# A change to a kernel

A Trainium2 kernel in Tile for eight cores. Each change is traced through the code before it is run; then its result is given, and at the end why.

## The inputs

From the reference program:

~~~python
D_MODEL = 1024
BATCH = 1
SEQ = 512
DEPTH = 1
HEAD_DIM = 64
A_Q_HEADS = 6
A_KV_HEADS = 2
A_GROUPS = A_Q_HEADS // A_KV_HEADS
B_Q_HEADS = 6
B_KV_HEADS = 2
B_GROUPS = B_Q_HEADS // B_KV_HEADS
M_HEADS = 4
N_MEM = 256
GRID_W = 64
Q_BLOCK = 128
WINDOW = 128
ROPE_THETA = 10000.0
N_BRANCHES = 3
N_EXPERTS = 32
TOP_K = 4
D_EXPERT = D_MODEL
SWIGLU_ALPHA = 1.702
SWIGLU_LIMIT = 7.0
MOE_BLOCK = 128
EPS = 1e-6
A_Q = A_Q_HEADS * HEAD_DIM
A_KV = A_KV_HEADS * HEAD_DIM
B_Q = B_Q_HEADS * HEAD_DIM
B_KV = B_KV_HEADS * HEAD_DIM
M_Q = M_HEADS * HEAD_DIM
GATE_W = N_BRANCHES * D_MODEL
IN_WIDTH = A_Q + 2 * A_KV + B_Q + 2 * B_KV + M_Q + GATE_W
kernel_name = "hybrid_gated_gqa_window_memory_moe_encoder"
_drawn_inputs = setup_float32
def setup_float32(seed: int = 0) -> dict:
    key = jax.random.key(0)
    ks = jax.random.split(key, 24)
    f32 = jnp.float32
    w = lambda k, shape, fan_in: jax.random.normal(k, shape, f32) * fan_in ** -0.5
    gain = lambda k, shape: 1.0 + 0.02 * jax.random.normal(k, shape, f32)
    small = lambda k, shape, sc: sc * jax.random.normal(k, shape, f32)
    L = DEPTH
    return {
        "x": jax.random.normal(ks[0], (BATCH, SEQ, D_MODEL), f32),
        "mem": jax.random.normal(ks[1], (BATCH, N_MEM, D_MODEL), f32),
        "norm_mix": gain(ks[2], (L, D_MODEL)),
        "w_in": w(ks[3], (L, D_MODEL, IN_WIDTH), D_MODEL),
        "q_norm_a": gain(ks[4], (L, HEAD_DIM)),
        "k_norm_a": gain(ks[5], (L, HEAD_DIM)),
        "sink_b": small(ks[6], (L, B_Q_HEADS), 0.5),
        "norm_mem": gain(ks[7], (L, D_MODEL)),
        "w_mem_kv": w(ks[8], (L, D_MODEL, 2 * M_Q), D_MODEL),
        "w_branch_a": w(ks[9], (L, A_Q, D_MODEL), A_Q),
        "w_branch_b": w(ks[10], (L, B_Q, D_MODEL), B_Q),
        "w_branch_m": w(ks[11], (L, M_Q, D_MODEL), M_Q),
        "w_out": w(ks[12], (L, D_MODEL, D_MODEL), D_MODEL),
        "norm_ffn": gain(ks[13], (L, D_MODEL)),
        "w_router": w(ks[14], (L, D_MODEL, N_EXPERTS), D_MODEL),
        "b_router": small(ks[15], (L, N_EXPERTS), 0.01),
        "w_gate_up": w(ks[16], (L, N_EXPERTS, D_MODEL, 2 * D_EXPERT), D_MODEL),
        "b_gate_up": small(ks[17], (L, N_EXPERTS, 2 * D_EXPERT), 0.02),
        "w_down": w(ks[18], (L, N_EXPERTS, D_EXPERT, D_MODEL), D_EXPERT),
        "b_down": small(ks[19], (L, N_EXPERTS, D_MODEL), 0.02),
        "norm_final": gain(ks[20], (D_MODEL,)),
    }
def setup_float32(seed=0):
    import zlib
    import numpy as np
    out = dict(_drawn_inputs(seed))
    spreads = {}
    factors = {'norm_mix': 3.018,
     'q_norm_a': 6.422,
     'k_norm_a': 7.023,
     'sink_b': 61.576,
     'norm_mem': 5.471,
     'b_gate_up': 18.361,
     'b_down': 21.312,
     'norm_final': 8.678,
     'norm_ffn': 4.428,
     'b_router': 6.634}
    for name, (base, spread) in spreads.items():
        noise = np.random.default_rng([zlib.crc32(name.encode()), seed]).standard_normal(out[name].shape)
        drawn = base * np.exp(spread * noise) if base else spread * noise
        out[name] = __import__('jax').numpy.asarray(drawn.astype(out[name].dtype))
    for name, factor in factors.items():
        out[name] = (out[name] * factor).astype(out[name].dtype)
    return out
def setup_inputs():
    return {k: jnp.asarray(v).astype(jnp.bfloat16) for k, v in setup_float32(0).items()}
~~~

## The kernel

This version passes the check below. Parts that the changes do not touch are left out, as marked.

~~~python
import numpy as np
import ml_dtypes
import concourse.bass as bass
from concourse import mybir
BF = mybir.dt.bfloat16
H16 = mybir.dt.float16
F32 = mybir.dt.float32
AF = mybir.ActivationFunctionType
OP = mybir.AluOpType
AX = mybir.AxisListType
GROUPS = [list(range(8))]
EPS = 1e-6
C = 104
def input_shard_spec():
    c8 = ("core_a", "core_b", "hbm")
    return {
        "x": (None, c8, None),
        "w_gate_up": (None, c8, None, None),
        "b_gate_up": (None, c8, None),
        "w_down": (None, c8, None, None),
        "b_down": (None, c8, None),
        "w_mem_kv": (None, None, c8),
    }
def _tables():
    s = np.arange(512)
    rows, cols = s // 64, s % 64
    def tab(pos, d):
        inv = np.float32(10000.0) ** (-np.arange(0, d, 2, dtype=np.float32) / np.float32(d))
        ang = pos.astype(np.float32)[:, None] * inv[None, :].astype(np.float32)
        c, sn = np.cos(ang), np.sin(ang)
        return np.concatenate([c, c], 1), np.concatenate([-sn, sn], 1)
# ... lines 32 to 38 left out
    win = np.where(np.abs(s[:, None] - s[None, :]) <= 128, 0.0, -240000.0)
    win = win.astype(ml_dtypes.bfloat16).reshape(8, 64, 512)
# ... lines 41 to 50 left out
    iota = np.tile(np.arange(128, dtype=np.float32), (128, 1))
    e2 = ((p[:, None] % 64) == (p[None, :] % 64)).astype(np.float32)
# ... lines 53 to 57 left out
def kernel(tc, ins, outs):
# ... lines 59 to 62 left out
    win_d = nc.inline_tensor(win_np, name="wintab")
# ... lines 64 to 67 left out
    pid_sp = nc.sync.partition_id()
    pid_dve = nc.vector.partition_id()
    def order(b, a, sync=False):
        cls = mybir.DependencyClass.Sync if sync else mybir.DependencyClass.NoSync
        raw = lambda v: v if isinstance(v, mybir.Instruction) else v.ins
        tc.add_manual_dep(raw(b), raw(a).name,
                          mybir.DependencyInfo(cls, mybir.DependencyReason.DATA), reason="order")
    def last_ins():
        return nc.cur_bb.bb.instructions[-1]
    bulk_log = []
    DEPTH = 4
    def bulk(out, in_, free=False):
        ins_ = nc.sync.dma_start(out=out, in_=in_)
        if not free and len(bulk_log) >= DEPTH:
            order(ins_, bulk_log[-DEPTH], sync=True)
        bulk_log.append(ins_)
        return ins_
    with tc.sbuf_pool(name="wp", bufs=10) as wp, tc.sbuf_pool(name="cst", bufs=1) as cp, \
            tc.psum_pool(name="ps", bufs=8) as pp:
        ta_cm = tc.sbuf_pool(name="ta", bufs=1)
        tp = ta_cm.__enter__()
        ap = tp
        def bank(shape, dt=F32):
            return pp.tile(shape, dt, name="bk", tag="bk")
        def wtile():
            return wp.tile([128, 4096], BF, name="w", tag="w")
        warm = cp.tile([128, 1], F32, name="warm")
        nc.vector.memset(warm[:], 0.0)
        x2 = cp.tile([128, 512], BF, name="x2")
        for h in range(2):
            nc.sync.dma_start(out=x2[h * 64:(h + 1) * 64, :], in_=x[:, h * 512:(h + 1) * 512])
        h1 = cp.tile([128, 256], H16, name="h1")
        nc.sync.dma_start(out=h1[:], in_=h1_d[:, :])
        ident, e2 = h1[:, 0:128], h1[:, 128:256]
        wkv_t = wtile()
        wkv = wkv_t[:].rearrange("p (k c) -> p k c", k=8)
        def load_wkv(k4, b):
            nc.sync.dma_start(out=wkv[:, k4 * 4:k4 * 4 + 4, b * 256:(b + 1) * 256],
                              in_=w_in[k4 * 512:(k4 + 1) * 512, 384 + b * 640:640 + b * 640]
                              .rearrange("(k p) c -> p k c", p=128))
        load_wkv(0, 0)
        gmix = ap.tile([128, 512], BF, name="gmix")
        for h in range(2):
            nc.sync.dma_start(out=gmix[h * 64:(h + 1) * 64, :],
                              in_=ins["norm_mix"][0][h * 512:(h + 1) * 512].unsqueeze(0).broadcast_to([64, 512]))
        gk = ap.tile([128, 64], BF, name="gk")
        nc.gpsimd.dma_start(out=gk[0:64, :], in_=ins["k_norm_a"][0].unsqueeze(0).broadcast_to([64, 64]))
        gq1 = ap.tile([128, 1], BF, name="gq1")
        for h in range(2):
            nc.gpsimd.dma_start(out=gq1[h * 64:(h + 1) * 64, :], in_=ins["q_norm_a"][0].unsqueeze(1))
        for k4, b in ((0, 1), (1, 0), (1, 1)):
            load_wkv(k4, b)
        rp = ap.tile([128, 128], F32, name="rp")
        nc.sync.dma_start(out=rp[:], in_=rope_d[bass.ds(pid_sp, 1)].rearrange("a p f -> (a p) f"))
        third, sixth = (pid_sp * 11) >> 5, (pid_sp * 11) >> 6
        q0 = pid_sp * 64 + third * 448
        wqs = ap.tile([128, 8, 128], BF, name="wqs")
        for h, off in ((0, q0), (1, q0 + 192 - sixth * 64)):
            nc.sync.dma_start(out=wqs[:, :, h * 64:(h + 1) * 64],
                              in_=w_in[:, bass.ds(off, 64)].rearrange("(k p) c -> p k c", p=128))
        rt = ap.tile([128, 4, 64], H16, name="rt")
        nc.sync.dma_start(out=rt[:], in_=ropet_d[bass.ds(pid_sp, 1)].rearrange("a p f -> (a p) f"))
        h2c = cp.tile([128, 290], H16, name="h2c")
        nc.sync.dma_start(out=h2c[:], in_=h2_d[:, :])
        tri, iota, sel = h2c[:, 0:128], h2c[:, 128:256], h2c[:, 256:274]
        t16 = h2c[:, 274:290]
        wg_t = wtile()
        wg = wg_t[:, 0:3072].rearrange("p (k c) -> p k c", k=8)
        def load_wg(j):
            for i in range(2 * j, 2 * j + 2):
                bulk(wg[:, i * 2:i * 2 + 2, :], w_in[i * 256:(i + 1) * 256, bass.ds(pid_sp * 384 + 1536, 384)]
                     .rearrange("(k p) c -> p k c", p=128))
        load_wg(0)
        load_wg(1)
        snk = ap.tile([128, 6], BF, name="snk")
        nc.sync.dma_start(out=snk[:], in_=ins["sink_b"][0].unsqueeze(0).broadcast_to([128, 6]))
        win = ap.tile([128, 512], BF, name="win")
        for h in range(2):
            nc.sync.dma_start(out=win[h * 64:(h + 1) * 64, :],
                              in_=win_d[bass.ds(pid_sp, 1)].rearrange("a p f -> (a p) f"))
        mem = ap.tile([128, 2, 1024], BF, name="mem", tag="m4", bufs=2)
        memv = ins["mem"][0].rearrange("(c p) d -> p c d", p=128)
        for c in range(2):
            bulk(mem[:, c, :], memv[:, c, :])
        wms = ap.tile([128, 8, 64], BF, name="wms")
        bulk(wms[:], ins["w_mem_kv"][0].rearrange("(p k) c -> p k c", k=8))
        wb = [wtile() for _ in range(2)]
        first_late = len(bulk_log)
        wb4 = [t[:].rearrange("p (i n) -> p i n", i=4) for t in wb]
        for bi, nm in enumerate(("w_branch_a", "w_branch_b")):
            for g in range(2):
                bulk(wb4[bi][g * 64:(g + 1) * 64, 0:3, :],
                     ins[nm][0][g * 192:(g + 1) * 192, :].rearrange("(i d) n -> d i n", i=3))
        for j in range(2):
            for hp in range(2):
                m0 = (j + 2 * hp) * 64
                bulk(wb4[j][hp * 64:(hp + 1) * 64, 3, :], ins["w_branch_m"][0][m0:m0 + 64, :], free=j == 1)
        late = bulk_log[first_late:first_late + 1]
        wbr = [wb4[0][:, i, :] for i in range(3)] + [wb4[1][:, i, :] for i in range(3)] + [wb4[0][:, 3, :], wb4[1][:, 3, :]]
        wr = ap.tile([128, 8, 32], BF, name="wr")
        nc.sync.dma_start(out=wr[:].rearrange("p (h c) e -> p h c e", h=2),
                          in_=ins["w_router"][0].rearrange("(h p c) e -> p h c e", h=2, c=4))
        wo = [wtile() for _ in range(2)]
        for j in range(8):
            bulk(wo[j // 4][:, (j % 4) * 1024:(j % 4 + 1) * 1024], ins["w_out"][0][j * 128:(j + 1) * 128, :])
        gffn = cp.tile([128, 512], BF, name="gffn")
        gfin = cp.tile([128, 512], BF, name="gfin")
        grw = ap.tile([1, 2, 1024], BF, name="grw")
        nc.sync.dma_start(out=grw[:, 0, :], in_=ins["norm_ffn"][0].unsqueeze(0))
        nc.sync.dma_start(out=grw[:, 1, :], in_=ins["norm_final"][0:1024].unsqueeze(0))
        br = cp.tile([128, 32], BF, name="br")
        nc.sync.dma_start(out=br[:], in_=ins["b_router"][0].unsqueeze(0).broadcast_to([128, 32]))
        bgr = cp.tile([64, 128], BF, name="bgr")
        nc.sync.dma_start(out=bgr[:], in_=ins["b_gate_up"][0].rearrange("e (c f) -> (e c) f", f=128))
        hT_all = cp.tile([128, 8, 512], H16, name="hT_all", tag="big8", bufs=3)
        ys = cp.tile([128, 4, 1024], H16, name="ys", tag="big8", bufs=3)
        def load_gu(e, q):
            t = wtile()
            src = ins["w_gate_up"][0, e].rearrange("(k p) c -> p k c", p=128)
            v = t[:].rearrange("p (j k c) -> p j k c", j=2, k=8)
            for j in range(2):
                c0 = j * 1024 + q * 256
                for kk in range(2):
                    bulk(v[:, j, kk * 4:kk * 4 + 4, :], src[:, kk * 4:kk * 4 + 4, c0:c0 + 256])
            return v
        def load_dn(e, q):
            t = wtile()
            src = ins["w_down"][0, e].rearrange("(k p) c -> p k c", p=128)
            for hh in range(4):
                bulk(t[:, hh * 1024:(hh + 1) * 1024].rearrange("p (k c) -> p k c", k=1),
                     src[:, q * 4 + hh:q * 4 + hh + 1, :])
            return t[:].rearrange("p (k c) -> p k c", k=4)
        h2a_t = cp.tile([128, 2, 8, 256], H16, name="h2a", tag="big8", bufs=3)
        h2a = [h2a_t[:, i] for i in range(2)]
        kv = ap.tile([128, 8, 256], H16, name="kv")
        qr = ap.tile([128, 8, 64], H16, name="qr")
        gT = ap.tile([128, 8, 192], H16, name="gT")
        Ga = cp.tile([128, 4, 32], H16, name="Ga")
        Ta = cp.tile([128, 4, 32], H16, name="Ta")
        kmv = ap.tile([128, 8, 128], H16, name="kmv")
# ... lines 208 to 210 left out
        def exchange(i, dst, src, **how):
            cc.remote_dma_broadcast_einops(dst, src, remote_sem=cc.sems[i], **how)
            cc.wait_inc(cc.sems[i], 16, acquire=[dst])
        ET = mybir.EngineType
        ms_cm = tc.manual_schedule(engines={ET.PE, ET.Activation, ET.DVE, ET.Pool})
        ms_cm.__enter__()
        zz = cp.tile([128, 128], BF, name="zz")
        nc.vector.memset(zz[:], 0.0)
        nc.vector.memset(gk[64:128], 1.0)
        nc.scalar.activation(warm[:], warm[:], AF.Exp)
        def keep_warm(n, src):
            bw = bank([128, 4, 128])
            for _ in range(n):
                nc.tensor.matmul(bw[:], src[:, 0:128], src[:, 0:128].unsqueeze(1).broadcast_to([128, 4, 128]), start=True, stop=True)
        mhalf = cp.tile([128, 1], F32, name="mhalf")
        nc.vector.memset(mhalf[:], -0.5)
        expo = cp.tile([128, 1], F32, name="expo")
        nc.vector.memset(expo[0:64], -0.5)
        nc.vector.memset(expo[64:128], 0.0)
        m2 = cp.tile([128, 128], F32, name="m2")
        nc.vector.tensor_scalar(out=m2[:], in0=e2, scalar1=1.0 / 1024, scalar2=None, op0=OP.mult)
        identb = ap.tile([128, 128], BF, name="identb")
        nc.vector.tensor_copy(identb[:], ident)
        ones = cp.tile([128, 128], H16, name="ones")
        nc.gpsimd.memset(ones[:], 1.0)
        ident32 = cp.tile([128, 128], F32, name="ident32")
        nc.gpsimd.tensor_copy(ident32[:], ident)
        ones32 = cp.tile([128, 1], F32, name="ones32")
        nc.vector.memset(ones32[:], 1.0)
        gsw = ap.tile([128, 64], BF, name="gsw")
# ... lines 241 to 244 left out
        ct = ap.tile([128, 64], F32, name="ct")
        st = ap.tile([128, 64], F32, name="st")
        def rstd_half(src, name, warm_n=0):
            junk = tp.tile([128, 512], BF, name="junk", tag="junk")
            ss = tp.tile([128, 1], F32, name="ss_" + name)
            nc.scalar.activation(junk[:], src, AF.Square, accum_out=ss[:])
            pm = bank([128, 1])
            nc.tensor.matmul(pm[:], m2[:], ss[:], start=True, stop=True)
            r = tp.tile([128, 1], F32, name="r_" + name)
            nc.vector.tensor_scalar(out=ss[:], in0=pm[:], scalar1=EPS, scalar2=None, op0=OP.add)
            nc.gpsimd.tensor_tensor(out=r[:], in0=ss[:], in1=mhalf[:], op=OP.pow)
            return r
        keep_warm(8, zz[:])
        r1 = rstd_half(x2[:], "x")
        keep_warm(5, zz[:])
        h16 = tp.tile([128, 512], H16, name="h16")
        nc.vector.scalar_tensor_tensor(out=h16[:], in0=x2[:], scalar=r1[:], in1=gmix[:], op0=OP.mult, op1=OP.mult)
        nc.gpsimd.tensor_tensor(out=ct[:], in0=rp[:, 0:64], in1=gk[:], op=OP.mult)
        nc.gpsimd.tensor_tensor(out=st[:], in0=rp[:, 64:128], in1=gsw[:], op=OP.mult)
# ... lines 264 to 266 left out
        hT = ap.tile([128, 8, 64], H16, name="hT")
        nc.vector.tensor_copy(hT[:].rearrange("p (h c) t -> p c h t", h=2), ph[:].rearrange("p c (h t) -> p c h t", h=2))
        exchange(1, hT_all[:], hT[:].rearrange("p k t -> p (k t)"), repeat="R p f -> S p R f")
        def swapped(ap2, heads, a):
            return ap2.rearrange("p (h b c) -> p h b c", h=heads * a, b=2)
        bkv = bank([128, 512])
        bks = bank([128, 128])
        for k in range(8):
# ... lines 275 to 278 left out
            for s in range(2):
                for b in range(2):
# ... lines 281 to 283 left out
                    nc.tensor.matmul(ov[:, :, s, :], l, wv[:, :, 1 - s, :], start=(k == 0 and s == 0),
                                     stop=(k == 7 and s == 1), skip_group_check=True)
        pay = ap.tile([128, 256], H16, name="pay")
        k16 = tp.tile([128, 2, 64], H16, name="k16")
        kf = [tp.tile([128, 2, 64], F32, name="kf%d" % i) for i in range(3)]
        hd = lambda p: p.rearrange("p (h d) -> p h d", d=64)
        bc2 = lambda t: t[:].unsqueeze(1).broadcast_to([128, 2, 64])
        nc.scalar.activation(kf[0][:], hd(bkv[:, 0:128]), AF.Square, scale=0.125)
        nc.vector.tensor_tensor(out=kf[2][:], in0=hd(bks[:]), in1=bc2(st), op=OP.mult)
        nc.scalar.copy(pay[:, 128:256], bkv[:, 128:256])
        ssk = tp.tile([128, 2], F32, name="ssk")
        nc.vector.tensor_reduce(out=ssk[:], in_=kf[0][:], axis=AX.X, op=OP.add)
        nc.vector.tensor_scalar(out=ssk[:], in0=ssk[:], scalar1=EPS, scalar2=None, op0=OP.add)
        fack = tp.tile([128, 2], F32, name="fack")
        nc.gpsimd.tensor_tensor(out=fack[:], in0=ssk[:], in1=expo[:].broadcast_to([128, 2]), op=OP.pow)
        nc.vector.tensor_tensor(out=kf[1][:], in0=hd(bkv[:, 0:128]), in1=bc2(ct), op=OP.mult)
        nc.vector.tensor_tensor(out=kf[1][:], in0=kf[1][:], in1=kf[2][:], op=OP.add)
        nc.vector.tensor_tensor(out=k16[:], in0=kf[1][:], in1=fack[:].unsqueeze(2).broadcast_to([128, 2, 64]), op=OP.mult)
        pkt = bank([128, 128], H16)
        nc.tensor.transpose(pkt[:], k16[:].rearrange("p a d -> p (a d)"), ident)
        nc.vector.tensor_copy(pay[:, 0:128], pkt[:])
        exchange(0, kv[:], pay[:], repeat="R p f -> S p R f")
        gqf = tp.tile([128, 1], F32, name="gqf")
        nc.vector.tensor_copy(gqf[:], gq1[:])
        gqh = tp.tile([128, 1], H16, name="gqh")
        nc.vector.tensor_copy(gqh[:], gq1[:])
        perm = [ap.tile([128, 128], H16, name="perm%d" % b) for b in range(2)]
# ... lines 311 to 315 left out
        pgs = bank([128, 1])
        nc.tensor.matmul(pgs[:], perm[0][:], gqh[:], start=True, stop=True)
        gqs = tp.tile([128, 1], F32, name="gqs")
        nc.vector.tensor_copy(gqs[:], pgs[:])
        ctT = ap.tile([128, 2, 64], F32, name="ctT")
        stT = ap.tile([128, 2, 64], F32, name="stT")
# ... lines 322 to 325 left out
        gm8 = ap.tile([128, 8], BF, name="gm8")
        nc.gpsimd.dma_start(out=gm8[:], in_=ins["norm_mem"][0].rearrange("(p k) -> p k", k=8))
        gf8 = ap.tile([128, 2, 4], BF, name="gf8")
        nc.gpsimd.dma_start(out=gf8[:], in_=ins["norm_ffn"][0].rearrange("(h p c) -> p h c", h=2, c=4))
        nc.gpsimd.dma_start(out=ys[C:C + 1].rearrange("p e c -> p (e c)"),
                            in_=ins["b_down"][0].rearrange("(o e) c -> o (e c)", o=1))
        keep_warm(1, zz[:])
        bq = bank([128, 8, 64])
        for k in range(8):
            nc.tensor.matmul(bq[:], wqs[:, k, :], hT_all[:, :, k * 64:(k + 1) * 64], start=(k == 0), stop=(k == 7))
        qs = ap.tile([128, 8, 64], H16, name="qs")
# ... lines 337 to 339 left out
        wmg = tp.tile([128, 8, 64], H16, name="wmg")
        nc.gpsimd.tensor_tensor(out=wmg[:], in0=wms[:], in1=gm8[:].unsqueeze(2).broadcast_to([128, 8, 64]), op=OP.mult)
        snk3 = cp.tile([128, 3], F32, name="snk3")
        tsel = tp.tile([128, 3, 6], F32, name="tsel")
        nc.vector.tensor_tensor(out=tsel[:], in0=sel.rearrange("p (a b) -> p a b", a=3),
                                in1=snk[:].unsqueeze(1).broadcast_to([128, 3, 6]), op=OP.mult)
        nc.vector.tensor_reduce(out=snk3[:], in_=tsel[:], axis=AX.X, op=OP.add)
        nsnk = cp.tile([128, 3], F32, name="nsnk")
        nc.vector.tensor_scalar(out=nsnk[:], in0=snk3[:], scalar1=-1.0, scalar2=None, op0=OP.mult)
        gs = ap.tile([128, 8, 192], H16, name="gs")
        def gates(i):
            pz = bank([128, 8, 64])
            for k in range(8):
                nc.tensor.matmul(pz[:], wg[:, k, i * 128:(i + 1) * 128], hT_all[:, :, k * 64:(k + 1) * 64],
                                 start=(k == 0), stop=(k == 7))
            return pz
        def gates_act(i, pz):
            nc.scalar.activation(gs[:, :, i * 64:(i + 1) * 64], pz[:], AF.Tanh, scale=0.5)
        z0 = gates(0)
        memT = tp.tile([128, 8, 256], BF, name="memT", tag="m4", bufs=2)
        ms = tp.tile([128, 2], F32, name="ms")
# ... lines 361 to 371 left out
        mr = tp.tile([128, 2], F32, name="mr")
# ... lines 373 to 376 left out
        qf = [tp.tile([128, 512], F32, name="qf%d" % i, tag="scr2", bufs=4)[:, 0:384]
              .rearrange("p (b i t) -> p b i t", b=2, i=3) for i in range(2)]
        sq = tp.tile([128, 192], F32, name="sq")
        qT = tp.tile([128, 2, 192], H16, name="qT")
# ... lines 381 to 388 left out
        nc.vector.tensor_scalar(out=ms[:], in0=ms[:], scalar1=EPS, scalar2=None, op0=OP.add)
        nc.gpsimd.tensor_tensor(out=mr[:], in0=ms[:], in1=mhalf[:].broadcast_to([128, 2]), op=OP.pow)
        keep_warm(2, zz[:])
        pf = [bank([128, 2]) for _ in range(2)]
        fse = tp.tile([128, 3], F32, name="fse")
        for g in range(2):
            r = slice(g * 64, g * 64 + 64)
            nc.tensor.matmul(pf[g][:, 0:1], sq[r, 0:128], ones32[r, :], start=True, stop=True)
            nc.tensor.matmul(pf[g][r, 1:2], sq[r, 128:192], ones32[r, :], start=True, stop=True)
        for g in range(2):
            r = slice(g * 64, g * 64 + 64)
            nc.vector.tensor_scalar(out=fse[:, g:g + 1], in0=pf[g][:, 0:1], scalar1=64 * EPS, scalar2=None, op0=OP.add)
            nc.vector.tensor_scalar(out=fse[r, 2:3], in0=pf[g][r, 1:2], scalar1=64 * EPS, scalar2=None, op0=OP.add)
        fs = tp.tile([128, 3], F32, name="fs")
        nc.gpsimd.tensor_tensor(out=fs[:], in0=fse[:], in1=mhalf[:].broadcast_to([128, 3]), op=OP.pow)
        keep_warm(2, zz[:])
        sc = {}
        def scores(T, bi):
            pscore = bank([128, 512])
            pv3 = pscore[:].rearrange("p (r t) -> p r t", r=8)
            first = bi == 0
            sk = dict(start=first, stop=True, skip_group_check=not first)
            kall = lambda g: kv[g * 64:(g + 1) * 64, :, bi * 64:bi * 64 + 64]
            if T < 2:
                r = slice(T * 64, T * 64 + 64)
                if bi == 1:
                    nc.tensor.matmul(pscore[:], e2[r, :], win[r, :], start=True, stop=False, skip_group_check=True)
                nc.tensor.matmul(pv3, qT[r, bi, 0:128], kall(T), **sk)
            else:
                for g in range(2):
                    r = slice(g * 64, g * 64 + 64)
                    if bi == 1:
                        nc.tensor.matmul(pscore[r, :], e2[r, 0:64], win[r, :], start=True, stop=False,
                                         skip_group_check=True)
                for g in range(2):
                    r = slice(g * 64, g * 64 + 64)
                    nc.tensor.matmul(pv3[r], qT[r, bi, 128:192], kall(g), **sk)
            sc[T, bi] = pscore
        def sm_a(key, ps_s, ncol, sink, fac=None):
            m = tp.tile([128, 1], F32, name="m", tag="m", bufs=6)
            nc.vector.tensor_reduce(out=m[:], in_=ps_s, axis=AX.X, op=OP.max)
            nb = tp.tile([128, 1], F32, name="nb", tag="nb", bufs=6)
            sm = tp.tile([128, 1], F32, name="sm", tag="sm", bufs=6)
            P = tp.tile([128, ncol], H16, name="P", tag="P%d" % ncol, bufs=3 if ncol == 512 else 2)
# ... lines 433 to 440 left out
            if sink is not None:
                es = tp.tile([128, 1], F32, name="es", tag="es", bufs=3)
                nc.scalar.activation(es[:], sink[0], AF.Exp, bias=nb[:])
            sc[key] = (P, sm, es)
        def sm_b(key, ncol):
            P, sm, es = sc[key]
            if es is not None:
                nc.vector.tensor_tensor(out=sm[:], in0=sm[:], in1=es[:], op=OP.add)
            rc = tp.tile([128, 1], F32, name="rc", tag="rc", bufs=4)
            nc.vector.reciprocal(rc[:], sm[:])
            Pn = tp.tile([128, ncol], H16, name="Pn", tag="Pn%d" % ncol, bufs=3 if ncol == 512 else 2)
            nc.vector.tensor_scalar(out=Pn[:], in0=P[:], scalar1=rc[:], scalar2=None, op0=OP.mult)
            sc[key] = Pn
        oT = tp.tile([128, 8, 64], H16, name="oT")
        PT = [tp.tile([128, 8, 128], H16, name="PT%d" % T, tag="scr2", bufs=4) for T in range(3)]
        def pt_tile(T):
            pt = bank([128, 8, 128], H16)
            for R in range(8):
                for bi in range(2):
                    nc.tensor.transpose(pt[bi * 64:(bi + 1) * 64, R, :], sc["P", T, bi][:, R * 64:(R + 1) * 64], ident)
            return pt
        def pt_copy(T, pt):
            nc.vector.tensor_copy(PT[T][:, 0:4, :], pt[:, 0:4, :])
            nc.scalar.copy(PT[T][:, 4:8, :], pt[:, 4:8, :])
        def A_(T, bi):
            sm_a(("P", T, bi), sc[T, bi][:], 512, (snk3[:, T:T + 1], nsnk[:, T:T + 1]) if bi == 1 else None, fs[:, T:T + 1] if bi == 0 else None)
        def B_(T, bi):
            sm_b(("P", T, bi), 512)
        for T in range(2):
# ... lines 470 to 475 left out
        pay2 = ap.tile([128, 2, 64], H16, name="pay2")
# ... lines 477 to 485 left out
        for bi in (1, 0):
# ... lines 487 to 504 left out
        kmT = tp.tile([128, 2, 256], H16, name="kmT")
# ... lines 506 to 517 left out
        mm2 = tp.tile([128, 2], F32, name="mm2")
        nbm, smm, rcm = (tp.tile([128, 2], F32, name="sm_m%d" % i) for i in range(3))
        Pm = [tp.tile([128, 256], H16, name="Pm%d" % j) for j in range(2)]
# ... lines 521 to 532 left out
        def pv_one(T, osl, qsl, g):
            og = slice(g * 64, g * 64 + 64)
            for R in range(8):
                for bi in range(2):
                    kr = slice(bi * 64, bi * 64 + 64)
                    nc.tensor.matmul(po[bi][og, osl], kv[kr, R, 128 + g * 64:128 + (g + 1) * 64], PT[T][kr, R, qsl],
                                     start=(R == 0), stop=(R == 7))
# ... lines 540 to 547 left out
        for bi in range(2):
            eng = (nc.vector.tensor_copy, nc.scalar.copy)[bi]
            eng(oT[:, 3 * bi:3 * bi + 3, :], po[bi][:].rearrange("p (i t) -> p i t", i=3))
        PTm = tp.tile([128, 4, 128], H16, name="PTm")
        nc.vector.tensor_copy(PTm[:], ptm[:])
        mT = tp.tile([128, 8, 64], H16, name="mT")
        mm_ = [tp.tile([128, 8, 64], H16, name="mm%d" % b) for b in range(3)]
        pbr = [bank([128, 8, 64]) for _ in range(3)]
        def branch(b, ks):
            for R in range(8):
                for i, k in enumerate(ks):
                    nc.tensor.matmul(pbr[b][:, R, :], wbr[k][:, R * 128:(R + 1) * 128], oT[:, k, :],
                                     start=(i == 0), stop=(i == len(ks) - 1))
        def gate_mul(b, Rs):
            nc.vector.scalar_tensor_tensor(out=mm_[b][:, Rs], in0=g24[:, b * 8 + Rs.start:b * 8 + Rs.stop, :], scalar=1.0,
                                           in1=pbr[b][:, Rs], op0=OP.add, op1=OP.mult)
# ... lines 564 to 592 left out
        xn = cp.tile([128, 512], F32, name="xn")
        nc.vector.scalar_tensor_tensor(out=xn[:], in0=pxo[:], scalar=0.5, in1=x2[:], op0=OP.mult, op1=OP.add)
        wr32 = ap.tile([128, 8, 32], F32, name="wr32")
        nc.gpsimd.tensor_tensor(out=wr32[:], in0=wr[:], in1=gf8[:].rearrange("p h c -> p (h c)").unsqueeze(2).broadcast_to([128, 8, 32]), op=OP.mult)
        bgT = cp.tile([128, 64], F32, name="bgT")
        bgf = tp.tile([64, 128], H16, name="bgf")
# ... lines 599 to 602 left out
        xnT = [tp.tile([128, 2, 128], F32, name="xnT%d" % i, tag="xnT%d" % i) for i in range(2)]
        nc.vector.tensor_copy(xnT[0][:], p2[0][:])
        xng = tp.tile([128, 512], F32, name="xng", tag="scr2", bufs=4)
# ... lines 606 to 608 left out
        h2s = ap.tile([128, 512], H16, name="h2s")
# ... lines 610 to 616 left out
        lg = tp.tile([128, 32], F32, name="lg")
        nc.vector.scalar_tensor_tensor(out=lg[tk], in0=pl[tk], scalar=r2[tk], in1=br[tk], op0=OP.mult, op1=OP.add)
        v8 = tp.tile([128, 8], F32, name="v8")
        nc.vector.max(out=v8[tk], in_=lg[tk])
        top = ap.tile([128, 32], H16, name="top")
        nc.vector.tensor_scalar(out=top[tk], in0=lg[tk], scalar1=v8[tk, 3:4], scalar2=None, op0=OP.is_ge)
        nv = tp.tile([128, 1], F32, name="nv")
        nc.vector.tensor_scalar(out=nv[tk], in0=v8[tk, 0:1], scalar1=-1.0, scalar2=None, op0=OP.mult)
        ex = tp.tile([128, 32], F32, name="ex")
        nc.scalar.activation(ex[tk], lg[tk], AF.Exp, bias=nv[tk])
        gsum = tp.tile([128, 1], F32, name="gsum")
        eg = tp.tile([128, 32], F32, name="eg")
        nc.vector.scalar_tensor_tensor(out=eg[tk], in0=lg[tk], scalar=v8[tk, 3:4], in1=ex[tk], op0=OP.is_ge, op1=OP.mult,
                                       accum_out=gsum[tk])
        rg = tp.tile([128, 1], F32, name="rg")
        nc.vector.reciprocal(rg[tk], gsum[tk])
        G = ap.tile([128, 32], H16, name="G")
# ... lines 634 to 644 left out
        nc.scalar.activation(bgv[:, :, 1], pbv[:, :, 1], AF.Copy, bias=1.0)
        keep_warm(10, h2s[:])
        ms_cm.__exit__(None, None, None)
        ta_cm.__exit__(None, None, None)
        tm_cm = tc.sbuf_pool(name="tm", bufs=1, reuse_waits="tile")
        tp = tm_cm.__enter__()
        mk = cp.tile([128, 4, 4], H16, name="mk")
        nc.vector.tensor_copy(mk[:], Ta[:, :, bass.ds(pid_dve * 4, 4)])
        pp_ = bank([128, 4, 4])
        nc.tensor.matmul(pp_[:], tri, mk[:], start=True, stop=False, skip_group_check=True)
        for i in range(3):
            nc.tensor.matmul(pp_[:, i + 1:4, :], ones[:], mk[:, i:i + 1, :].broadcast_to([128, 3 - i, 4]),
                             start=False, stop=(i == 2), skip_group_check=True)
        keep_warm(3, zz[:])
        pen = tp.tile([128, 4, 4], F32, name="pen")
        nc.vector.tensor_scalar(out=pen[:], in0=mk[:], scalar1=-4096.0, scalar2=4096.0, op0=OP.mult, op1=OP.add)
        pos = cp.tile([128, 4, 4], F32, name="pos")
        nc.vector.tensor_tensor(out=pos[:], in0=pp_[:], in1=pen[:], op=OP.add)
        ST = cp.tile([128, 4, 512], H16, name="ST")
        Ss, Sgs, xs_last = [None] * 4, [None] * 4, [None]
        def select(e):
            S = tp.tile([128, 4, C], H16, name="S", tag="S", bufs=2)
            nc.vector.tensor_tensor(out=S[:], in0=iota[:, 0:C].unsqueeze(1).broadcast_to([128, 4, C]),
                                    in1=pos[:, :, e:e + 1].broadcast_to([128, 4, C]), op=OP.is_equal)
            Ss[e] = S
        def select_gates(e):
            S = Ss[e]
            Sg = tp.tile([128, 4, C + 2], H16, name="Sg", tag="Sg", bufs=2)
            nc.gpsimd.tensor_tensor(out=Sg[:, :, 0:C], in0=S[:], in1=Gl[:, :, e:e + 1].broadcast_to([128, 4, C]), op=OP.mult)
            nc.gpsimd.tensor_copy(Sg[:, :, C:C + 1], Gl[:, :, e:e + 1])
            Sgs[e] = Sg
        def gather(e):
            S = Ss[e]
            pg = [bank([128, 4, C]) for _ in range(2)]
            for c2 in range(2):
                for h in range(2):
                    for c in range(c2 * 2, c2 * 2 + 2):
                        for i in range(4):
                            nc.tensor.matmul(pg[h][:, c, :], h2a[c2][:, h * 4 + i, (c % 2) * 128:(c % 2 + 1) * 128], S[:, i, :],
                                             start=(i == 0), stop=(i == 3))
            xs = tp.tile([128, 8, C], H16, name="xs", tag="xs", bufs=2)
            xs_last[0] = nc.vector.tensor_copy(xs[:, 0:4], pg[0][:])
            nc.scalar.copy(xs[:, 4:8], pg[1][:])
            return xs
        def slot_side(e):
            pst = bank([128, 4, 128], H16)
            for i in range(4):
                nc.tensor.transpose(pst[0:C + 1, i, :], Sgs[e][:, i, 0:C + 1], ident)
            nc.scalar.copy(ST[0:C + 1, e, :], pst[0:C + 1].rearrange("p i t -> p (i t)"))
        def gate_up(e, xs, fill=()):
            act = tp.tile([128, 8, C], H16, name="act", tag="act", bufs=2)
            for q in range(4):
# ... lines 697 to 706 left out
                gt = tp.tile([128, 2, C], H16, name="gt", tag="gt", bufs=2)
                lt = tp.tile([128, 2, C], H16, name="lt", tag="lt", bufs=2)
                th = tp.tile([128, 2, C], H16, name="th", tag="th", bufs=2)
# ... lines 710 to 721 left out
        def down(e, act):
            wdq = [load_dn(e, 0), load_dn(e, 1)]
            pd = [bank([128, 512]) for _ in range(2)]
            for f in range(8):
                for h in range(2):
                    nc.tensor.matmul(pd[h][0:C], act[:, f, :], wdq[f // 4][:, f % 4, h * 512:(h + 1) * 512],
                                     start=(f == 0), stop=(f == 7))
            for h in range(2):
                nc.scalar.activation(ys[0:C, e, h * 512:(h + 1) * 512], pd[h][0:C], AF.Copy, scale=0.5)
        yp = cp.tile([128, 2, 2, 4, 256], H16, name="yp", tag="big8", bufs=3)
        def combine_part(i, q, es, add=False):
            pc = bank([128, 512])
            for j in es:
                nc.tensor.matmul(pc[:], ST[0:C + 1, j, i * 128:(i + 1) * 128],
                                 ys[0:C + 1, j, q * 512:(q + 1) * 512], start=(j == es[0]), stop=(j == es[-1]))
            dst, src = yp[:, :, q, i, :], pc[:].rearrange("p (a f) -> p a f", a=2)
            if add:
                nc.vector.tensor_tensor(out=dst, in0=src, in1=dst, op=OP.add)
            else:
                nc.scalar.copy(dst, src)
        select(0)
        xs = gather(0)
        Gl = cp.tile([128, 4, 4], H16, name="Gl")
        order(nc.vector.tensor_copy(Gl[:], Ga[:, :, bass.ds(pid_dve * 4, 4)]), xs_last[0])
        select_gates(0)
        for e in range(3):
            if e == 1:
                pcnt = bank([128, 4, 4])
                nc.tensor.matmul(pcnt[0:1], ones[:, 0:1], mk[:], start=True, stop=True)
                cnt = tp.tile([1, 4], F32, name="cnt")
                nc.vector.tensor_reduce(out=cnt[:], in_=pcnt[0:1].rearrange("p r e -> p e r"), axis=AX.X, op=OP.add)
                cmax = tp.tile([1, 1], F32, name="cmax")
                nc.vector.tensor_reduce(out=cmax[:], in_=cnt[:], axis=AX.X, op=OP.max)
                nr = tp.tile([1, 1], F32, name="nr")
# ... lines 756 to 758 left out
                nri = cp.tile([1, 1], mybir.dt.int32, name="nri")
                nc.vector.tensor_copy(nri[:], nr[:])
                ENG = [ET.PE, ET.Activation, ET.DVE, ET.Pool, ET.SP]
                n_more = nc.values_load(nri[0:1, 0:1], engines=ENG, min_val=0, max_val=511 // C)
                sumL = tp.tile([128, 8, 128], H16, name="sumL")
# ... lines 764 to 766 left out
            act = gate_up(e, xs, fill={(2, 0): (0, 0), (2, 1): (0, 1), (3, 0): (1, 0), (3, 1): (1, 1)} if e == 2 else ())
            slot_side(e)
            select(e + 1)
            select_gates(e + 1)
            xs = gather(e + 1)
            down(e, act)
        slot_side(3)
        for i in range(2):
            for q in range(2):
                combine_part(i, q, (2,), add=True)
                combine_part(2 + i, q, (0, 1, 2))
        xhi = tp.tile([128, 512], BF, name="xhi")
        xlo = tp.tile([128, 512], BF, name="xlo")
        nc.gpsimd.tensor_copy(xhi[:], xn[:])
        nc.gpsimd.tensor_tensor(out=xlo[:], in0=xn[:], in1=xhi[:], op=OP.subtract)
        def more_round(e):
            pb = [bank([128, 512]) for _ in range(4)]
            pbh = bank([128, 8, 128], H16)
            S = tp.tile([128, 4, C], H16, name="S", tag="S", bufs=2)
            nc.vector.tensor_tensor(out=S[:], in0=iota[:, 0:C].unsqueeze(1).broadcast_to([128, 4, C]),
                                    in1=pos[:, :, bass.ds(e, 1)].broadcast_to([128, 4, C]), op=OP.is_equal)
            rows = tp.tile([128, 1024], H16, name="rows2", tag="rows2")
            xs2 = tp.tile([128, 8, C], H16, name="xs2", tag="xs2")
# ... lines 790 to 794 left out
            def turn(dst):
                for c in range(8):
                    nc.tensor.transpose(pbh[:, c, 0:C], rows[0:C, c * 128:(c + 1) * 128], ident[0:C, 0:C])
                nc.vector.tensor_copy(dst, pbh[:, :, 0:C])
            turn(xs2[:])
            bgrow = tp.tile([1, 2048], BF, name="bgrow", tag="bgrow")
            nc.gpsimd.dma_start(out=bgrow[:], in_=ins["b_gate_up"][0][bass.ds(e, 1), :])
            g2 = tp.tile([128, 512], F32, name="g2", tag="g2")
            l2 = tp.tile([128, 512], F32, name="l2", tag="l2")
            t2 = tp.tile([128, 512], F32, name="t2", tag="t2")
            for q in range(2):
                for j in range(2):
                    c0 = j * 1024 + q * 512
                    w = tp.tile([128, 8, 512], BF, name="w2", tag="w2", bufs=2)
                    nc.gpsimd.dma_start(out=w[:], in_=ins["w_gate_up"][0, bass.ds(e, 1), :, c0:c0 + 512]
                                        .rearrange("e (k p) c -> p (e k) c", p=128))
                    for k in range(8):
                        nc.tensor.matmul(pb[j][0:C, :], xs2[:, k, :], w[:, k, :], start=(k == 0), stop=False)
                    nc.tensor.matmul(pb[j][0:C, :], ones[0:1, 0:C], bgrow[0:1, c0:c0 + 512], start=False, stop=True)
                nc.vector.tensor_scalar(out=g2[0:C], in0=pb[0][0:C], scalar1=7.0, scalar2=None, op0=OP.min)
                nc.vector.tensor_scalar(out=l2[0:C], in0=pb[1][0:C], scalar1=7.0, scalar2=-7.0, op0=OP.min, op1=OP.max)
# ... lines 816 to 820 left out
            ys2 = tp.tile([128, 1024], H16, name="ys2", tag="ys2")
            for q in range(2):
                w = tp.tile([128, 4, 1024], BF, name="w2", tag="w2", bufs=2)
# ... lines 824 to 831 left out
            Sg = tp.tile([128, 4, C + 2], H16, name="Sg", tag="Sg", bufs=2)
# ... lines 833 to 835 left out
            ST2 = tp.tile([128, 4, 128], H16, name="ST2", tag="ST2")
# ... lines 837 to 849 left out
        GR = [(0, 0, 0, 256), (1, 0, 0, 256), (0, 1, 0, 256), (1, 1, 0, 128), (1, 1, 128, 128)]
        NG = len(GR)
        yr = [cp.tile([128, 4, GR[g][3]], H16, name="yr%d" % g) for g in range(NG)]
        fa = cp.tile([128, 8, 512], BF, name="fa")
        rr = cp.tile([128, 8, 1], F32, name="rr")
        with tc.collective(replica_groups=GROUPS, shared_outs=[t[:] for t in yr + [fa, rr]], sems=2 * NG + 1) as cc:
            xg = tp.tile([128, 512], BF, name="xg")
            ss3 = tp.tile([128, 3], F32, name="ss3")
# ... lines 858 to 869 left out
            def acols(g):
                c0 = GR[g][1] * 256 + GR[g][2]
                return slice(c0, c0 + GR[g][3])
            def cols(g):
                a = acols(g)
                return slice(GR[g][0] * 512 + a.start, GR[g][0] * 512 + a.stop)
            def down_cols(g, kk):
                h, a, f0, w = GR[g]
                if kk == 0:
                    pds[g] = bank([128, w])
                for f in range(kk * 4, kk * 4 + 4):
                    nc.tensor.matmul(pds[g][0:C], act[:, f, :], wd_h[a][:, f, h, f0:f0 + w], start=(f == 0), stop=(f == 7))
                if kk == 1:
                    nc.scalar.activation(ys[0:C, 3, cols(g)], pds[g][0:C], AF.Copy, scale=0.5)
            def combine_cols(g):
                h, a, f0, w = GR[g]
                for i2 in range(2):
                    pc = bank([128, 2, w])
                    dve = i2 == 0 or w == 256
                    dst = yp[:, a, h, i2 * 2:i2 * 2 + 2, f0:f0 + w]
                    if not dve:
                        nc.tensor.matmul(pc[:], ident, dst, start=True, stop=False, skip_group_check=True)
                    for i in range(2):
                        nc.tensor.matmul(pc[:, i], ST[0:C + 1, 3, (i2 * 2 + i) * 128:(i2 * 2 + i + 1) * 128], ys[0:C + 1, 3, cols(g)],
                                         start=(dve and i == 0), stop=(i == 1), skip_group_check=True)
                    if dve:
                        nc.vector.tensor_tensor(out=dst, in0=pc[:], in1=dst, op=OP.add)
                    else:
                        nc.scalar.copy(dst, pc[:])
                cc.remote_dma_broadcast_einops(yr[g][:], yp[:, a, h, :, f0:f0 + w], remote_sem=cc.sems[g],
                                               rearrange="R (S t) i f -> S (R t) i f")
            def wait_y(g):
                cc.wait_inc(cc.sems[g], 16, acquire=[yr[g][:]])
            def residual_cols(g):
                pss[g] = bank([128, GR[g][3]])
                for n, t in enumerate((xhi, xlo)):
                    nc.tensor.matmul(pss[g][rows_of(g)], ident[:, rows_of(g)], t[:, acols(g)], start=(n == 0), stop=False,
                                     skip_group_check=True)
            def sum_cols(g):
                h, a, f0, w = GR[g]
                r, ac = rows_of(g), acols(g)
                res = pss[g] is not None
                ps = pss[g] if res else bank([128, w])
                for i in range(4):
                    nc.tensor.matmul(ps[r], sumL[:, h * 4 + i, r], yr[g][:, i, :], start=(i == 0 and not res), stop=(i == 3),
                                     skip_group_check=True)
                if res:
                    xv = ps[r]
                else:
                    x3 = tp.tile([128, 256], F32, name="x3", tag="x3", bufs=2)
                    nc.vector.tensor_tensor(out=x3[r], in0=ps[r], in1=xn[r, ac], op=OP.add)
                    xv = x3[r]
                junk = tp.tile([128, 256], BF, name="junk3", tag="junk3", bufs=2)
                sc3 = (0, 0, 1, 1, 2)[g]
                nc.scalar.activation(junk[r, 0:w], xv, AF.Square, accum_out=ss3[r, sc3:sc3 + 1])
                nc.vector.tensor_tensor(out=xg[r, ac], in0=xv, in1=gfin[r, ac], op=OP.mult)
            def send_x(g):
                r, ac = rows_of(g), acols(g)
                cc.remote_dma_broadcast_einops(fa[r, :, ac], xg[r, ac], remote_sem=cc.sems[NG + g], repeat="R p f -> S p R f")
            with tc.manual_schedule(engines={ET.PE, ET.Activation, ET.DVE, ET.Pool}):
# ... lines 930 to 941 left out
                wait_y(1)
                down_cols(3, 1)
                down_cols(4, 1)
                sum_cols(0)
                combine_cols(3)
                combine_cols(4)
                sum_cols(1)
                send_x(0)
                wait_y(2)
                send_x(1)
                residual_cols(3)
                residual_cols(4)
                sum_cols(2)
                wait_y(3)
                sum_cols(3)
                wait_y(4)
                sum_cols(4)
                pm = bank([128, 1])
                for n in range(3):
# ... lines 961 to 963 left out
                r3 = tp.tile([128, 1], F32, name="r3")
# ... lines 965 to 971 left out
            for R0, R1 in ((0, 2), (2, 4), (4, 8)):
                for R in range(R0, R1):
                    nc.vector.tensor_scalar(out=fa[:, R], in0=fa[:, R], scalar1=rr[:, R], scalar2=None, op0=OP.mult)
                for h in range(2):
                    eng = {(0, 0): nc.sync, (0, 1): nc.gpsimd}.get((R0, h), (nc.scalar, nc.sync)[h])
                    eng.dma_start(out=ov[h][:, R0:R1], in_=fa[h * 64:(h + 1) * 64, R0:R1])
        tm_cm.__exit__(None, None, None)
~~~

## The check

Each version is built for the chip and then run in the instruction-level simulator with its race detector on. The run must end, and the outputs must be finite and agree with the reference within bounds. A version can fail by a data race, a semaphore race, a deadlock, NaN or inf, wrong values, a read of memory that it has not written, or a refusal by the build. The simulator fills memory that was never written with NaN and refuses most reads of bytes that still belong to an earlier tile. Tile gives a tile its slot at its first write; tiles of one tag take their slots in the order in which the code first writes them, while other ready work may be reordered; a deadlock over slots is found when the kernel is built.

## Change 1, to the kernel above

~~~diff
--- before.py
+++ after.py
@@ -106,10 +106,8 @@
                               in_=w_in[k4 * 512:(k4 + 1) * 512, 384 + b * 640:640 + b * 640]
                               .rearrange("(k p) c -> p k c", p=128))
         load_wkv(0, 0)
-        gmix = ap.tile([128, 512], BF, name="gmix")
-        for h in range(2):
-            nc.sync.dma_start(out=gmix[h * 64:(h + 1) * 64, :],
-                              in_=ins["norm_mix"][0][h * 512:(h + 1) * 512].unsqueeze(0).broadcast_to([64, 512]))
+        gmr = ap.tile([1, 1024], BF, name="gmr")
+        nc.sync.dma_start(out=gmr[:], in_=ins["norm_mix"][0].unsqueeze(0))
         gk = ap.tile([128, 64], BF, name="gk")
         nc.gpsimd.dma_start(out=gk[0:64, :], in_=ins["k_norm_a"][0].unsqueeze(0).broadcast_to([64, 64]))
         gq1 = ap.tile([128, 1], BF, name="gq1")
@@ -141,10 +139,8 @@
         load_wg(1)
         snk = ap.tile([128, 6], BF, name="snk")
         nc.sync.dma_start(out=snk[:], in_=ins["sink_b"][0].unsqueeze(0).broadcast_to([128, 6]))
-        win = ap.tile([128, 512], BF, name="win")
-        for h in range(2):
-            nc.sync.dma_start(out=win[h * 64:(h + 1) * 64, :],
-                              in_=win_d[bass.ds(pid_sp, 1)].rearrange("a p f -> (a p) f"))
+        win = ap.tile([64, 512], BF, name="win")
+        nc.sync.dma_start(out=win[:], in_=win_d[bass.ds(pid_sp, 1)].rearrange("a p f -> (a p) f"))
         mem = ap.tile([128, 2, 1024], BF, name="mem", tag="m4", bufs=2)
         memv = ins["mem"][0].rearrange("(c p) d -> p c d", p=128)
         for c in range(2):
@@ -256,7 +252,10 @@
             return r
         keep_warm(8, zz[:])
         r1 = rstd_half(x2[:], "x")
-        keep_warm(5, zz[:])
+        gmix = bank([128, 512])
+        for h in range(2):
+            nc.tensor.matmul(gmix[h * 64:(h + 1) * 64, :], ones[0:1, 0:64], gmr[0:1, h * 512:(h + 1) * 512], start=True, stop=True)
+        keep_warm(3, zz[:])
         h16 = tp.tile([128, 512], H16, name="h16")
         nc.vector.scalar_tensor_tensor(out=h16[:], in0=x2[:], scalar=r1[:], in1=gmix[:], op0=OP.mult, op1=OP.mult)
         nc.gpsimd.tensor_tensor(out=ct[:], in0=rp[:, 0:64], in1=gk[:], op=OP.mult)
@@ -412,13 +411,13 @@
             if T < 2:
                 r = slice(T * 64, T * 64 + 64)
                 if bi == 1:
-                    nc.tensor.matmul(pscore[:], e2[r, :], win[r, :], start=True, stop=False, skip_group_check=True)
+                    nc.tensor.matmul(pscore[:], e2[0:64, :], win[:], start=True, stop=False, skip_group_check=True)
                 nc.tensor.matmul(pv3, qT[r, bi, 0:128], kall(T), **sk)
             else:
                 for g in range(2):
                     r = slice(g * 64, g * 64 + 64)
                     if bi == 1:
-                        nc.tensor.matmul(pscore[r, :], e2[r, 0:64], win[r, :], start=True, stop=False,
+                        nc.tensor.matmul(pscore[r, :], e2[0:64, 0:64], win[:], start=True, stop=False,
                                          skip_group_check=True)
                 for g in range(2):
                     r = slice(g * 64, g * 64 + 64)
@@ -663,7 +662,7 @@
         ST = cp.tile([128, 4, 512], H16, name="ST")
         Ss, Sgs, xs_last = [None] * 4, [None] * 4, [None]
         def select(e):
-            S = tp.tile([128, 4, C], H16, name="S", tag="S", bufs=2)
+            S = tp.tile([128, 4, C], H16, name="S", tag="S", bufs=4)
             nc.vector.tensor_tensor(out=S[:], in0=iota[:, 0:C].unsqueeze(1).broadcast_to([128, 4, C]),
                                     in1=pos[:, :, e:e + 1].broadcast_to([128, 4, C]), op=OP.is_equal)
             Ss[e] = S
@@ -769,8 +768,9 @@
             select(e + 1)
             select_gates(e + 1)
             xs = gather(e + 1)
+            if e == 2:
+                slot_side(3)
             down(e, act)
-        slot_side(3)
         for i in range(2):
             for q in range(2):
                 combine_part(i, q, (2,), add=True)
@@ -782,7 +782,7 @@
         def more_round(e):
             pb = [bank([128, 512]) for _ in range(4)]
             pbh = bank([128, 8, 128], H16)
-            S = tp.tile([128, 4, C], H16, name="S", tag="S", bufs=2)
+            S = tp.tile([128, 4, C], H16, name="S", tag="S", bufs=4)
             nc.vector.tensor_tensor(out=S[:], in0=iota[:, 0:C].unsqueeze(1).broadcast_to([128, 4, C]),
                                     in1=pos[:, :, bass.ds(e, 1)].broadcast_to([128, 4, C]), op=OP.is_equal)
             rows = tp.tile([128, 1024], H16, name="rows2", tag="rows2")
@@ -942,9 +942,9 @@
                 wait_y(1)
                 down_cols(3, 1)
                 down_cols(4, 1)
-                sum_cols(0)
                 combine_cols(3)
                 combine_cols(4)
+                sum_cols(0)
                 sum_cols(1)
                 send_x(0)
                 wait_y(2)
~~~

### Trace

1. The hunks in order.
   - Hunk 1: SBUF `gmix` [128,512] BF with two broadcast loads becomes `gmr` [1,1024] BF with one load, in pool `ta`.
   - Hunk 2: `win` shrinks from [128,512], loaded twice, to [64,512], loaded once.
   - Hunk 3: `gmix` becomes a PSUM bank (tag `bk`, 8 slots) filled by two K=1 matmuls; `keep_warm(5, ...)` becomes 3.
   - Hunk 4: in `scores`, the window-bias matmuls read `e2[0:64, ...]` and `win[:]` instead of `e2[r, ...]` and `win[r, :]`.
   - Hunks 5 and 7: tag `S` goes from 2 to 4 buffers in both users.
   - Hunk 6: `slot_side(3)` moves into the trip e=2, before `down(2, act)`.
   - Hunk 8: `sum_cols(0)` moves behind `combine_cols(3)` and `combine_cols(4)`.

2. Hunk 1, contents. `ins["norm_mix"][0].unsqueeze(0)` is [1,1024] and `gmr[:]` is [1,1024] BF: same dtype, contiguous, no cast, so a sync-queue DMA may carry it. All 1024 values land in partition 0. The matmul for h reads `gmr[0:1, h * 512:(h + 1) * 512]`: 0..511, then 512..1023, the same halves the old loads placed at partitions 0-63 and 64-127. The DMA is traced before the matmul, so Tile supplies the wait.

3. Hunk 3, operands. Is `ones` written yet? `nc.gpsimd.memset(ones[:], 1.0)` stands before `keep_warm(8, zz[:])`, hence before the new matmuls; the next Pool instruction, `ident32`, does not touch it. The lhsT is [1,64], the rhs [1,512], and the output [64,512] fp32, exactly one 2 KiB bank. The fp16 by bf16 pair also occurs in `ones[0:1, 0:C]` against `bgrow`. Each product is 1 × gain with a single term, so fp32 holds the gain exactly.

4. Hunk 3, flags and reader. Both matmuls use `start=True` in one bank. Does the second destroy the first? h=0 writes partitions 0-63 (quadrants 0, 1), h=1 writes 64-127 (quadrants 2, 3). The Trainium skill's PSUM page says a first matmul clears bits, not data, and only in the quadrants written. Both halves survive. Both operands start at partition 0, so there is one row tile. The reader is a VectorE op with `in0=x2` in SBUF and `in1=gmix[:]` in PSUM: one PSUM tensor input, which is permitted.

5. Hunk 3, banks. The order on `bk` is the warm bank of 8, `pm`, `gmix`, the warm bank of 3, then `ph`, `bkv`, `bks`. At most a handful live at once, and `gmix` is freed by the DVE product that `ph` itself depends on. The DVE product waits for `r1` (Pool pow) and `gmix` (PE); neither waits on it. No cycle. Lines 264 to 266 are left out.

6. Hunks 2 and 4, values. `e2[p, m]` is 1 where p % 64 == m % 64. With p in 0..63 only, output row m receives `win[m % 64]`, for m = 0, 63, 64 and 127 giving rows 0, 63, 0, 63. The old T=1 product gave the same with p in 64..127. For T=2, `e2[0:64, 0:64]` is the 64×64 identity, giving `win[m]` on each half. Every read of `win` is within 64 partitions, and lhsT and rhs both start at 0. Values are right if the matmuls follow one another.

7. Hunk 4, placement in the array. Do the two matmuls into `pscore` still use the same rows? For T=0, bi=1: bias on rows 0-63, then `qT[r, bi, 0:128]` with r = 0..63 and `kall(0)` on rows 0-63. Same row tile, so strictly in sequence.
   For T=1, bi=1: r = 64..127. The bias now reads `e2[0:64, :]` and `win[:]`, rows 0-63, writing all 128 partitions of `pscore`. The next instruction is `nc.tensor.matmul(pv3, qT[r, bi, 0:128], kall(T), **sk)` with qT and kv at partitions 64-127: rows 64-127, writing the same 128 partitions and the same 512 columns. Before the change both sat on rows 64-127.

8. Are those two ordered by anything? Both are on PE, so Tile adds no semaphore between them. The tensor-engine page of the Trainium skill has matmuls on distinct row groups run concurrently, starting about 4 ns apart; each streams 512 columns, so they overlap for nearly their whole length. FIFO order of start and end does not keep the writes apart. The PSUM page says different row tiles cannot access one bank at the same time and that software must synchronise them; two such writes in one bank × quadrant raise PSUM_COLLISION or leave wrong sums. Tile's own bank protection gives two TensorE instructions queue order only, and names row tiles as the exception.

9. Could a neighbour hold them apart? In T=1 nothing stands between the two calls. The T=1 score also accumulates onto the bias (`start=False`), so it depends on a write that may be in flight. For T=2, bi=1: bias g=0 and g=1 both come from rows 0-63; then score g=0 on rows 0-63 writes `pv3[0:64]`; then score g=1 on rows 64-127 writes `pv3[64:128]`, whose bias from rows 0-63 is two matmuls earlier. The g=0 score also sits on rows 0-63, so it starts after the biases have streamed; its output is in other quadrants. That case is less exposed than T=1.

10. The surrounding code fits this reading. `pf[g]` is one bank per g where `sq[r, ...]` changes row half, and `po[bi]` is one bank per `bi` where `kr` changes row half. Each keeps the row tiles of overlapping outputs in separate banks. The removed duplicate of `win` served the same separation in `scores`.

11. Contrast with mixed heights in `more_round`: K=128 matmuls followed by a K=1 matmul into `pb[j]`. The full-height tile includes row 0, so those two share rows and cannot run side by side. That does not excuse the T=1 pair, whose row ranges are disjoint.

12. Hunks 5 and 7. One S slot is 4·104·2 = 832 bytes, so two more cost 1664 bytes in `tm`; `ta` grows by about 1 KiB (2048 for `gmr` against 1024), and `win` keeps its bytes per partition. The total cannot be formed from the visible lines. Extra buffers only relax slot waits.

13. Hunk 6. At e=2, `select_gates(3)` has filled `Sgs[3]` columns 0..C before `slot_side(3)` transposes columns 0..C. It needs one bank, and writes `ST[0:C + 1, 3, :]`, which `down(2)` neither reads nor writes. The later `combine_cols` reads follow. Closed.

14. Hunk 8. `combine_cols(3)` and `(4)` need `pds[3]` and `pds[4]`, finished by `down_cols(3, 1)` and `(4, 1)` just before. They do not read what `sum_cols(0)` writes. Sends 3 and 4 now leave earlier, which no printed wait opposes. A `pss[0]`, if allocated in left-out lines 930 to 941, stays live for four more `pc` tiles, each released by its own evacuation. No cycle is shown.

15. The one fault found is met in the scores phase: the T=1, bi=1 bias and score matmuls, on disjoint row tiles, write one bank × quadrant with nothing between them. It occurs on every schedule, because PE order is fixed by `manual_schedule`. The values would be right if serialised, so the forecast is a PSUM bank conflict reported as a race, ahead of any comparison of values.

Verdict before the run: it fails with a data race (chance of passing: 10 in 100).

### Result

The version failed with a data race.

~~~text
concourse.bass_interp.WorkerRaceCondition: Worker process crashed during simulation: 1 (exit code 1), 2 (exit code 1), 4 (exit code 1), 5 (exit code 1), 6 (exit code 1), 7 (exit code 1)
Worker 1 raised bass_rust.PsumBankConflict: PSUM bank conflict (core 0): PE WRITE(bk_459) and the earlier PE WRITE(bk_459) both use PSUM bank 4, partitions 0-31, and nothing orders them: the earlier instruction is PE instruction #229 and engine PE is only synchronized with PE instructions through #209. PSUM collision: two Tensor Engine matmuls from different row tiles (stationary operands at SBUF partitions 0 and 64, tiling mode 64x128) write the same PSUM bank quadrant (partitions 0-127 and 0-127) without ordering. The PE array runs different row tiles of one tiling mode concurrently; on trn2 [cut]
Prior Instruction I-460 :  PE Matmult out=[dt.float32@bk_459_set:[[512, 128], [1, 512]]] in=[dt.bfloat16@win_145_set:[[512, 64], [1, 512]], dt.float16@h1_115_set+128:[[256, 64], [1, 128]]] start_tensor_calc=True stop_tensor_calc=False tile_size=(64, 128) tile_position=(0, 0) ldweights=False  layer=timed_kernel
Current Instruction I-461 :  PE Matmult out=[dt.float32@bk_459_set:[[512, 128], [1, 512]]] in=[dt.float16@kv_186_set+131136:[[2048, 64], [256, 8], [1, 64]], dt.float16@qT_421_set+24768:[[384, 64], [1, 128]]] start_tensor_calc=False stop_tensor_calc=True tile_size=(64, 128) tile_position=(64, 0) ldweights=False  layer=timed_kernel
Prior Instruction Traceback:
File "kernel.py", line 470, in kernel
scores(T, bi)
File "kernel.py", line 414, in scores
nc.tensor.matmul(pscore[:], e2[0:64, :], win[:], start=True, stop=False, skip_group_check=True)
~~~

## Trying a fix

Steps 7 and 8 found it: I-460 reads `win` at tile_position (0, 0), I-461 `kv` and `qT` at (64, 0), both writing bank 4. The `T == 2`, `g == 1` pair repeats the slip. Both need bias operands on rows `r`, hence `win` in both halves.

~~~diff
--- before.py
+++ after.py
@@ -140,6 +140,8 @@
         snk = ap.tile([128, 6], BF, name="snk")
         nc.sync.dma_start(out=snk[:], in_=ins["sink_b"][0].unsqueeze(0).broadcast_to([128, 6]))
-        win = ap.tile([64, 512], BF, name="win")
-        nc.sync.dma_start(out=win[:], in_=win_d[bass.ds(pid_sp, 1)].rearrange("a p f -> (a p) f"))
+        win = ap.tile([128, 512], BF, name="win")
+        for h in range(2):
+            nc.sync.dma_start(out=win[h * 64:(h + 1) * 64, :],
+                              in_=win_d[bass.ds(pid_sp, 1)].rearrange("a p f -> (a p) f"))
         mem = ap.tile([128, 2, 1024], BF, name="mem", tag="m4", bufs=2)
         memv = ins["mem"][0].rearrange("(c p) d -> p c d", p=128)
@@ -412,5 +414,5 @@
                 r = slice(T * 64, T * 64 + 64)
                 if bi == 1:
-                    nc.tensor.matmul(pscore[:], e2[0:64, :], win[:], start=True, stop=False, skip_group_check=True)
+                    nc.tensor.matmul(pscore[:], e2[r, :], win[r, :], start=True, stop=False, skip_group_check=True)
                 nc.tensor.matmul(pv3, qT[r, bi, 0:128], kall(T), **sk)
             else:
@@ -418,5 +420,5 @@
                     r = slice(g * 64, g * 64 + 64)
                     if bi == 1:
-                        nc.tensor.matmul(pscore[r, :], e2[0:64, 0:64], win[:], start=True, stop=False,
+                        nc.tensor.matmul(pscore[r, :], e2[r, 0:64], win[r, :], start=True, stop=False,
                                          skip_group_check=True)
                 for g in range(2):
~~~

Each bias and the score added to it again share one row tile, for T = 0, 1 and both halves of T = 2. `win` takes 1024 bytes per partition either way, so space is unchanged. The PSUM `gmix`, the four `S` buffers and the moved `slot_side(3)` and `sum_cols(0)` stay. The risk left is a later fault in those; it looks small. Chance of passing: 88 in 100.

The patched version passed the check.

The run confirms that bias and score on one row tile pass the check with the rest of the change in place; the patched version was not run on a chip. The patch cures the fault and adds no wait between bias and score. It gives up hunks 2 and 4: the single load and half-height `win`. The T=2, g=1 pair, which the report had not reached, is mended by the same slices. The remaining hunks passed together and none was tested alone.

## Why change 1 failed

The Trainium skill's PSUM page decides it: two TensorE writes from different row tiles of one tiling mode into one bank × quadrant collide when they overlap in time, and software has to keep them apart. Queue order does not do so across such row tiles. Before the change `e2[r, :]` and `win[r, :]` put each bias on the row tile of the score that adds to it. A chip would be harmed too: that page reports error 1004 for such writes into one bank × quadrant at 4 or more columns, and here each has 512.

The trace in hindsight. The forecast was right, by the right pair. Steps 7 and 8 decided it. Step 9 is false at "so it starts after the biases have streamed". The g=0 score writes `pscore` partitions 0-63 and the g=1 bias partitions 64-127, so they are different column tiles, and row and column tiles can run concurrently. The T=2, g=1 score can therefore also overlap its bias. No run showed this, as the report stops at T=1, and the patched version's `win[r, :]` removes it. Step 10 is inexact at "served the same separation": `scores` has one bank per tile, and the duplicate kept each bias on the row tile of its score instead of giving row tiles separate banks. The patched version still has the `gmr`, `S`, `slot_side(3)` and `sum_cols(0)` edits. Its pass settles for the check what steps 5, 12 and 14 left open, some of which rested on left-out lines, and agrees with step 13.

To carry over. When an edit moves a matmul operand to other partitions, compare its row range with that of every neighbouring matmul writing the same PSUM bank × quadrant: there, different row tiles of one tiling mode need an ordering that PE queue order does not give. The T=2 scores of g=0 and g=1 come from different row tiles into one bank but different quadrants, and the version with them passed.
